# A change to a kernel

A Trainium2 kernel in raw Bass. Each change is traced through the code before it is run; then its result is given, and at the end why.

## The inputs

From the reference program:

~~~python
D_MODEL = 1024
BATCH = 1
SEQ = 1024
DEPTH = 1
DEC_BATCH = 8
DEC_SEQ = 16
PAST_LEN = 256
CHUNK = 64
Q_BLOCK = 128
RET_HEADS = 8
RET_HD = 64
FOX_HEADS = 8
FOX_HD = 64
D_RET = RET_HEADS * RET_HD
D_FOX = FOX_HEADS * FOX_HD
D_MIX = D_RET + D_FOX
IN_COLS = 4 * D_RET + 3 * D_FOX + FOX_HEADS
SPLITS = [D_RET, 2 * D_RET, 3 * D_RET, 4 * D_RET, 4 * D_RET + D_FOX, 4 * D_RET + 2 * D_FOX, 4 * D_RET + 3 * D_FOX]
ROPE_BASE = 10000.0
N_KEYS = 128
N_EXPERTS = N_KEYS * N_KEYS
PEER_HEADS = 8
PEER_DKEY = 256
PEER_HALF = PEER_DKEY // 2
PEER_TOPK = 16
PEER_BLOCK = 128
EPS = 1e-6
kernel_name = 'retention_fox_peer_streaming_step'
F32 = jnp.float32
_drawn_inputs = setup_inputs
def setup_inputs(seed: int = 0) -> dict:
    key = jax.random.key(seed)
    ks = jax.random.split(key, 20)
    nrm = jax.random.normal
    return {
        'x_prompt': nrm(ks[0], (BATCH, SEQ, D_MODEL), F32),
        'x_sample': nrm(ks[1], (DEC_BATCH, DEC_SEQ, D_MODEL), F32),
        'cache_fox_k': nrm(ks[2], (DEPTH, DEC_BATCH, PAST_LEN, FOX_HEADS, FOX_HD), F32),
        'cache_fox_v': nrm(ks[3], (DEPTH, DEC_BATCH, PAST_LEN, FOX_HEADS, FOX_HD), F32),
        'cache_fox_logf': jax.nn.log_sigmoid(2.0 + nrm(ks[4], (DEPTH, DEC_BATCH, PAST_LEN, FOX_HEADS), F32)),
        'state_ret': 0.5 * nrm(ks[5], (DEPTH, DEC_BATCH, RET_HEADS, RET_HD, RET_HD), F32),
        'norm1_g': 1.0 + 0.02 * nrm(ks[6], (DEPTH, D_MODEL), F32),
        'w_in': nrm(ks[7], (DEPTH, D_MODEL, IN_COLS), F32) * (D_MODEL ** -0.5),
        'b_f': 2.0 + 0.5 * nrm(ks[8], (DEPTH, FOX_HEADS), F32),
        'fox_qn_g': 1.0 + 0.02 * nrm(ks[9], (DEPTH, FOX_HEADS, FOX_HD), F32),
        'fox_kn_g': 1.0 + 0.02 * nrm(ks[10], (DEPTH, FOX_HEADS, FOX_HD), F32),
        'ret_out_g': 1.0 + 0.02 * nrm(ks[11], (DEPTH, RET_HEADS, RET_HD), F32),
        'fox_out_g': 1.0 + 0.02 * nrm(ks[12], (DEPTH, FOX_HEADS, FOX_HD), F32),
        'w_out': nrm(ks[13], (DEPTH, D_MIX, D_MODEL), F32) * (D_MIX ** -0.5),
        'norm2_g': 1.0 + 0.02 * nrm(ks[14], (DEPTH, D_MODEL), F32),
        'peer_wq': nrm(ks[15], (DEPTH, D_MODEL, PEER_HEADS * PEER_DKEY), F32) * (D_MODEL ** -0.5),
        'peer_keys': nrm(ks[16], (DEPTH, 2, PEER_HEADS, N_KEYS, PEER_HALF), F32) * (PEER_HALF ** -0.5),
        'peer_u': nrm(ks[17], (DEPTH, N_EXPERTS, D_MODEL), F32) * (D_MODEL ** -0.5),
        'peer_v': nrm(ks[18], (DEPTH, N_EXPERTS, D_MODEL), F32) * (PEER_HEADS ** -0.5),
    }
def setup_inputs(seed=0):
    import zlib
    import numpy as np
    out = dict(_drawn_inputs(seed))
    spreads = {}
    factors = {'fox_qn_g': 3.387,
     'fox_kn_g': 2.723,
     'ret_out_g': 12.222,
     'fox_out_g': 7.645,
     'norm2_g': 7.889}
    for name, (base, spread) in spreads.items():
        noise = np.random.default_rng([zlib.crc32(name.encode()), seed]).standard_normal(out[name].shape)
        drawn = base * np.exp(spread * noise) if base else spread * noise
        out[name] = __import__('jax').numpy.asarray(drawn.astype(out[name].dtype))
    for name, factor in factors.items():
        out[name] = (out[name] * factor).astype(out[name].dtype)
    return out
~~~

## The kernel

This version passes the check below. Parts that the changes do not touch are left out, as marked.

~~~python
import math
import numpy as np
import concourse.bass as bass
from concourse import mybir
from contextlib import ExitStack
F32 = mybir.dt.float32
BF16 = mybir.dt.bfloat16
U32 = mybir.dt.uint32
I32 = mybir.dt.int32
ALU = mybir.AluOpType
ACT = mybir.ActivationFunctionType
AX = mybir.AxisListType
P = 128
D = 1024
KC = D // P
NP_TOK, NB, NS, PAST = 1024, 8, 16, 256
TILES = (NP_TOK + NB * NS) // P
PT = NP_TOK // P
ST = PT
NH, HD = 8, 64
GW = NH * HD
PAIRS = NH // 2
EPS = 1e-6
# ... lines 24 to 26 left out
def emit(nc, a):
    ctx = ExitStack()
    with ctx:
        def sb(name, shape, dt=F32):
            return ctx.enter_context(nc.sbuf_tensor(name, shape, dt))
        def flat(name, n):
            return sb(name, [P, n])
        M = flat("M", 51488)
        Hreg, Wreg, Rreg = M[:, 0:9216], M[:, 9216:17408], M[:, 17408:35840]
# ... lines 36 to 38 left out
        hT = Hreg[:, :].rearrange("p (k n) -> p k n", k=KC)
        wbuf = Wreg[:, :].rearrange("p (s k c) -> p s k c", s=2, k=KC)
# ... lines 41 to 45 left out
        ident = sb("ident", [P, P])
# ... lines 47 to 59 left out
        nhalf = sb("nhalf", [P, NH])
        gain_fox = spare[:, 0:GW]
        grow = spare[:, GW:GW + D]
# ... lines 63 to 69 stand in the diff
        held = ctx.enter_context(nc.semaphore("held"))
        def after(engine, semaphore, value):
            engine.wait_ge(semaphore, value)
            engine.sem_inc(held, 1)
# ... lines 74 to 78 left out
        def program(body):
            phases.append(body)
            with ExitStack() as ph:
                def sem(name):
                    used.append(nc.alloc_semaphore(f"{name}_{len(phases)}"))
                    return used[-1]
                def ps(name, shape):
                    return ph.enter_context(nc.psum_tensor(f"{name}_{len(phases)}", shape, F32))
                block = ph.enter_context(nc.Block())
                body(block, sem, ps)
        def phase_norm(block, sem, ps):
# ... lines 90 to 151 left out
            def _(dve):
# ... lines 153 to 156 left out
                for t in range(TILES + 1):
                    if t < TILES:
# ... lines 159 to 161 left out
                        nc.vector.scalar_tensor_tensor(out=xs[:, t % 2, :], in0=xt[:, t, :],
                                                       scalar=small[:, 32 + t:33 + t], in1=grow1,
                                                       op0=ALU.mult, op1=ALU.mult).then_inc(xs_done, 1)
# ... lines 165 to 169 left out
            def _(pe):
                pe.wait_ge(const_in, n_const)
                for t in range(TILES):
# ... lines 173 to 176 left out
                    for k in range(KC):
                        last = nc.tensor.transpose(tp[2 * (t % 2) + k // 4][:, k % 4, :],
# ... lines 179 to 187 stand in the diff
                norder = {n: m for m, n in enumerate(normed)}
                w_in = [sem(f"w_in{i}") for i in range(2)]
# ... lines 190 to 207 left out
                def heads(ap):
                    return ap.rearrange("p (h d) -> p h d", h=NH)
# ... lines 210 to 254 left out
                def _(pe):
# ... lines 256 to 265 left out
                    if with_ff:
# ... lines 267 to 274 left out
                        for t in range(TILES):
# ... lines 276 to 282 stand in the diff
                        if n >= 3:
                            pe.wait_ge(z_free[n % 3], n // 3)
                        for k in range(KC):
# ... lines 286 to 292 stand in the diff
                            turn(n - 2)
                    for n in range(len(steps) - 2, len(steps)):
# ... lines 295 to 306 left out
                def _(act):
                    def evacuate(n):
# ... lines 309 to 312 left out
                        nc.scalar.copy(dst[:, :, t * P:(t + 1) * P], tp[m % 2][:, :, :]).then_inc(ev_done, 1)
# ... lines 314 to 357 left out
                def _(pool):
                    steps_done = 0
                    for m, n in enumerate(normed):
# ... lines 361 to 367 left out
                        ins = nc.gpsimd.tensor_tensor(small[:, 32 + o:40 + o], small[:, 16 + o:24 + o],
# ... lines 369 to 457 left out
        def phase_retention(block, sem, ps):
# ... lines 459 to 555 left out
            def _(dve):
# ... lines 557 to 581 left out
                def spread(h):
# ... lines 583 to 598 left out
            def _(act):
# ... lines 600 to 607 left out
                nc.scalar.copy(oT, opT[:, :, :]).then_inc(oTc, 1)
# ... lines 609 to 612 left out
        GT = TILES // GROUPS
        NR = 9
        def tiles_of(g):
            return [t for t in range(GT * g, GT * g + GT) if t < PT]
        FOX = [(g, h, t) for g in range(GROUPS) for h in range(NH) for t in tiles_of(g)]
# ... lines 618 to 625 stand in the diff
                held = [banks[b] for b in names if b in banks]
                for b in names:
                    banks[b] = (engine, name)
                return held
            def fox(g, n):
# ... lines 631 to 635 left out
                wait = [("sp", ("load", g)), ("sp", ("loadq", g))] if n == FIRST[g] else []
                old = [("act", ("foxs", g, n - 2))] if n - 2 >= FIRST[g] else []
                free = [("pe", ("foxp", g, n - 3))] if n - 3 >= FIRST[g] else []
                cb = [("sp", ("decay", g, h))] if h >= 2 else []
                add(rest, ("foxs", g, n),
                    pe=(0.2 + 0.35 * (t + 1), *wait, *bank("AB" if t >= 4 else "AB"[n % 2], "dve", ("foxs", g, n))),
                    dve=(0.25 + 0.125 * (t + 1), ("pe", ("foxs", g, n)), *old, *cb),
                    act=(0.3 + 0.11 * (t + 1), ("dve", ("foxs", g, n)), *free))
            def probs(g, n):
                t, nt = FOX[n][2], len(tiles_of(g))
                old = [("pe", ("foxv", g, n - 2))] if n - 2 >= FIRST[g] else []
# ... lines 647 to 652 left out
            def values(g, n):
# ... lines 654 to 659 left out
                if done % (2 * nt) == 0:
# ... lines 661 to 666 stand in the diff
                chosen = [("dve", ("rgate", g - 1, GT - 1))] if g else []
                if nt < GT:
# ... lines 669 to 671 left out
                    for b in range(NB + 1):
# ... lines 673 to 682 left out
                        add(rest, ("snorm", g, b), sp=(20.0, ("pe", ("sscore", g, b))),
                            dve=(0.7, ("act", ("sscore", g, b)), ("pe", ("skeys", g, b))))
# ... lines 685 to 691 stand in the diff
                        fox(g, n)
# ... lines 693 to 698 left out
                for i in range(GT):
                    old = [("dve", ("hsum", g, i - 1))] if i else []
# ... lines 701 to 710 left out
                for kind, i, *q in (s for tick in ticks for s in tick):
                    if kind == "hnorm":
                        add(rest, ("hnorm", g, i), dve=(1.4, ("pool", ("hpow", g))))
                    elif kind == "hturn":
                        old = [("pe", ("hmm", g, i - 2, 3))] if i >= 2 else []
                        add(rest, ("hturn", g, i), pe=(2.6, ("dve", ("hnorm", g, i)), *bank("AB", "act", ("hturn", g, i))),
                            act=(1.4, ("pe", ("hturn", g, i)), *old))
                    elif kind == "hmm":
                        c, half = divmod(q[0], 2)
# ... lines 720 to 726 left out
                for i in range(GT + 1):
                    if i < GT:
                        old = [("pe", ("hxt", g, i - 2))] if i >= 2 else []
                        add(rest, ("hxn", g, i), dve=(1.3, ("pool", ("hpow2", g)), *old))
                    if i >= 1:
                        j = i - 1
# ... lines 733 to 746 stand in the diff
                        add(rest, ("rq", g, i, 0), pe=(3.8, data, *last, *bank("AB"[i % 2], "act", ("rq", g, i, 1))))
                        add(rest, ("rq", g, i, 1), pe=(3.8,), act=(0.7, ("pe", ("rq", g, i, 1)), *old))
                    for p in range(5):
                        if i < n and p == 2:
                            old = [("pe", ("rscore", g, i - 2))] if i >= 2 else []
                            add(rest, ("rturn", g, i), pe=(1.4, ("act", ("rq", g, i, 1)), *bank("C", "act", ("rturn", g, i))),
                                act=(0.7, ("pe", ("rturn", g, i)), *old))
                        if i < n and p == 3:
                            old = [("dve", ("rtop", g, i - 2, 4))] if i >= 2 else []
# ... lines 756 to 759 left out
                for i in range(GT):
                    top = ("rtop", g, 4 * i + 3 if g == 0 else n - GT + i, 4)
                    for p in range(CAND):
                        add(choice, ("rcand", g, i, p), dve=(1.15, ("dve", top)))
# ... lines 764 to 770 stand in the diff
            engines = ("pe", "dve", "act", "pool", "sp")
            slack = {"pe": 2.5, "dve": 2.5, "act": 0.5, "pool": 2.0, "sp": 0.0}
            count = {"pe": 32 * TILES, "dve": P * TILES, "act": 32 * TILES, "pool": P * TILES, "sp": 3 * TILES}
            queue = {e: [[s for s in th if e in s[1]] for th in threads] for e in engines}
# ... lines 775 to 780 stand in the diff
                need = queue[e][th][at[e][th]][1][e][1]
# ... lines 782 to 813 left out
            while True:
# ... lines 815 to 834 left out
                if th is not None:
                    name, parts = queue[e][th][at[e][th]]
                    at[e][th] += 1
# ... lines 838 to 848 stand in the diff
                    if i % 4 == 3:
# ... lines 850 to 854 left out
                elif e == "pe":
                    free[e] = start + 3.0 + (2.0 if i % 32 in (28, 31) else 0.0)
# ... lines 857 to 862 stand in the diff
            ring = [M[:, 2 * i * D:2 * (i + 1) * D] for i in (4, 5, 6, 7, 8, 0, 1, 2, 3)]
            xrep = M[:, 18432:22528].rearrange("p (j d) -> p j d", j=4)
            xTn = M[:, 22528:23552].rearrange("p (k n) -> p k n", k=KC)
            xb = M[:, 23552:24576]
# ... lines 867 to 879 stand in the diff
                return M[:, o:o + 4096].rearrange("p (k c) -> p k c", k=KC)
            fq = M[:, 34304:35840].rearrange("p (r n) -> p r n", r=PAIRS)
# ... lines 882 to 885 left out
            S = M[:, S0:S0 + 10528]
# ... lines 887 to 889 left out
            pT = S[:, 7168:9216].rearrange("p (s j q) -> p s j q", s=2, j=8)
# ... lines 891 to 919 left out
            keys4 = M[:, 16384:18432].rearrange("p (s i n) -> p s i n", s=4, i=4)
# ... lines 921 to 928 stand in the diff
            gate = sb("gate", [P, P])
# ... lines 930 to 935 stand in the diff
            C, Dk = ps("c", [P, 512]), ps("d", [P, 512])
# ... lines 937 to 942 stand in the diff
            kv_in, fq_in, mix_in, cb_in = sem("kv_in"), sem("fq_in"), sem("mix_in"), [sem("cb_in0"), sem("cb_in1")]
            s_done, ttr_done, exp_done = sem("s_done"), sem("ttr_done"), sem("exp_done")
            ta_mm, tb_mm, pta, ptb, pv_done, ov_ev = (sem(x) for x in ("ta_mm", "tb_mm", "pta", "ptb", "pv_done", "ov_ev"))
            otr_mm, ofin, dlink, x_in = sem("otr_mm"), sem("ofin"), sem("dlink"), sem("x_in")
            sc_in, ck_in, cv_in = sem("sc_in"), [sem("ck_in0"), sem("ck_in1")], [sem("cv_in0"), sem("cv_in1")]
# ... lines 948 to 953 stand in the diff
            xsq, xrs, xn_done, xt_mm, xT_ev, xT_out = (sem(x) for x in ("xsq", "xrs", "xn_done", "xt_mm", "xT_ev", "xT_out"))
            wq_in, key_in = [sem(f"wq_in{b}") for b in range(4)], [sem(f"key_in{b}") for b in range(4)]
# ... lines 956 to 965 left out
            def _(sp):
                def load_decay(u):
                    g, h = u // NH, u % NH
                    w = (tiles_of(g)[-1] + 1) * P
                    sp.dma_start(cB[:, u % 2, 0:w], a["csd"][h:h + 1, 0:w].partition_broadcast(P)
                                 .rearrange("p a c -> p (a c)")).then_inc(cb_in[u % 2], 16)
# ... lines 972 to 990 stand in the diff
                        load_decay(NH * g)
                        load_decay(NH * g + 1)
                    elif kind == "loadq":
# ... lines 994 to 996 left out
                        sp.dma_start(fq, a["qts"][:, :, t0 * P:(t0 + GT) * P]).then_inc(fq_in, 16)
# ... lines 998 to 1009 stand in the diff
                        load_decay(NH * g + h)
                    elif kind == "sload":
                        sp.wait_ge(s_mm, 4 * GT * g)
                        sp.dma_start(kTs, a["kts"][:, :, NP_TOK:]).then_inc(sc_in, 16)
                        sp.dma_start(qs, a["qts"][:, :, NP_TOK:]).then_inc(sc_in, 16)
# ... lines 1015 to 1033 left out
                    elif kind == "hload":
                        sp.wait_ge(ofin, 4 * g + 4)
                        for i in range(GT):
                            t = GT * g + i
                            src = a["x_prompt"][0, t * P:(t + 1) * P, :] if t < PT else \
                                a["x_sample"].rearrange("b t d -> (b t) d")
# ... lines 1040 to 1048 stand in the diff
                        sp.dma_start(a["x1"][t], xt[:, arg[0], :]).then_inc(x1_out, 16)
                        if g and arg[0] == GT - 1:
                            sp.wait_ge(y_mm, 2 * t + 2)
                            load_wq(g, 0)
                            load_wq(g, 1)
                    elif kind == "hxt":
# ... lines 1055 to 1057 left out
                        if g and arg[0] == GT - 1:
                            for b in range(2):
                                sp.dma_start(keysT(g, b), a["keys_t"][:, 4 * b:4 * b + 4, :]).then_inc(key_in[b], 16)
                    elif kind == "rload":
                        b = arg[0] + 1
                        if 2 <= b < 4:
# ... lines 1064 to 1066 left out
                            sp.dma_start(keysT(g, b), a["keys_t"][:, 4 * b:4 * b + 4, :]).then_inc(key_in[b], 16)
# ... lines 1068 to 1097 left out
                        load_xTn(t + 1)
# ... lines 1099 to 1104 stand in the diff
                def rsqrt(lo, n, scale):
                    nc.gpsimd.tensor_scalar(small[:, lo + n:lo + 2 * n], small[:, lo:lo + n], scale, EPS,
                                            ALU.mult, ALU.add).then_inc(pstep, 1)
                    steps_done[0] += 1
# ... lines 1109 to 1115 stand in the diff
                            last = nc.gpsimd.tensor_tensor(small[:, 24 + 8 * i:32 + 8 * i], small[:, 24 + 8 * i:32 + 8 * i],
                                                           nhalf[:, :], ALU.pow)
                        last.then_inc(rs_done, 1)
                    elif kind == "hpow2":
                        pool.wait_ge(xsq, GT * g + GT)
                        rsqrt(48, GT, 1.0 / D)
                        nc.gpsimd.tensor_tensor(small[:, 51:54], small[:, 51:54], nhalf[:, 0:GT], ALU.pow).then_inc(xrs, 1)
# ... lines 1123 to 1132 left out
                nc.gpsimd.memset(ones0, 1.0).then_inc(ones_set, 1)
# ... lines 1134 to 1140 left out
            def _(act):
# ... lines 1142 to 1150 left out
                def copy_probs(n, second):
                    g, h, t = FOX[n]
                    if second:
                        act.wait_ge(tb_mm, WIDE[n + 1])
                        nc.scalar.copy(pT[:, n % 2, 4:t + 1, :], four(C)[:, 0:t - 3, :]).then_inc(ptb, 1)
                    else:
# ... lines 1157 to 1160 left out
                        nc.scalar.copy(pT[:, n % 2, 0:j, :], four(C)[:, 0:j, :]).then_inc(pta, 1)
                def copy_values(n):
                    g, h, t = FOX[n]
                    b0, u = 64 * (h % 2), 4 * g + h // 2
# ... lines 1165 to 1167 left out
                    nc.scalar.copy(oTs[b0:b0 + 64, u % 2, t - GT * g, :], Dk[b0:b0 + 64, 0:P]).then_inc(ov_ev, 1)
                def move_blocks(src, dst, sem_moved):
                    for b in range(4):
                        for j in range(4):
                            nc.scalar.copy(dst[32 * b:32 * b + 32, :, j],
# ... lines 1173 to 1179 stand in the diff
                    elif kind == "foxq":
# ... lines 1181 to 1294 left out
            def _(pe):
                held_by = {}
                def claim(banks, semaphore, value):
                    for b in banks:
                        if b in held_by:
                            pe.wait_ge(*held_by[b])
                        held_by[b] = (semaphore, value)
                def scores(n):
                    g, h, t = FOX[n]
                    b0, r, i, width = 64 * (h % 2), h // 2, t - GT * g, (t + 1) * P
                    if n == FIRST[g]:
                        pe.wait_ge(fq_in, 16 * (g + 1))
                        pe.wait_ge(kv_in, 32 * (g + 1))
                    if width <= 512:
                        claim("AB"[n % 2], ttr_done, n + 1)
                    else:
                        claim("AB", ttr_done, n + 1)
                    s = fox_bank(n)
# ... lines 1313 to 1319 stand in the diff
                    g, h, t = FOX[n]
# ... lines 1321 to 1328 left out
                def values(n):
                    g, h, t = FOX[n]
                    b0 = 64 * (h % 2)
                    pe.wait_ge(pta, n + 1)
# ... lines 1333 to 1344 stand in the diff
                    elif kind == "foxq":
                        turn_probs(arg[0], True)
# ... lines 1347 to 1352 stand in the diff
# ... lines 1353 to 1440 left out
                    elif kind == "rq":
                        i, half = 4 * GT * g + arg[0], arg[1]
# ... lines 1443 to 1459 left out
                    elif kind == "rscore":
# ... lines 1461 to 1463 left out
                        pe.wait_ge(key_in[b], 16 * (g + 1))
# ... lines 1465 to 1471 left out
                def replicate_x(t, j):
                    if j == 0:
                        pe.wait_ge(xTn_in, 16 * (t + 1))
                    for half in range(2):
# ... lines 1476 to 1482 left out
                                                        start=True, stop=True)
# ... lines 1484 to 1489 stand in the diff
                    for c in range(2):
# ... lines 1491 to 1507 left out
            def _(dve):
# ... lines 1509 to 1514 left out
                def dl(ins):
                    dlinks[0] += 1
                    ins.then_inc(dlink, 1)
                    dve.wait_ge(dlink, dlinks[0])
                def heads(ap):
                    return ap.rearrange("p (h d) -> p h d", h=NH)
# ... lines 1521 to 1545 left out
                def choose(g, tt):
# ... lines 1547 to 1601 left out
                    nc.vector.scalar_tensor_tensor(out=idxf, in0=sel[:, 0, :], scalar=float(NKEY),
                                                   in1=sel[:, 1, :], op0=ALU.mult, op1=ALU.add).then_inc(sel_done, 1)
                    nc.vector.tensor_tensor(ef, cval, bc(cval[:, :, 0:1], [P, PH, TOPK]), ALU.subtract
                                            ).then_inc(csub, 1)
# ... lines 1606 to 1612 stand in the diff
                        if t == GT * g:
# ... lines 1614 to 1621 left out
                    elif kind == "fout":
# ... lines 1623 to 1627 left out
                        nc.vector.tensor_tensor(mix[:, 0:nt, c:c + 2 * HD].rearrange("p i (a d) -> p i a d", a=2),
                                                C[:, 0:nt * P].rearrange("p (i a d) -> p i a d", i=nt, a=2),
                                                bc(inv[:, 0:nt, 2 * r:2 * r + 2].unsqueeze(3), [P, nt, 2, HD]),
                                                ALU.mult).then_inc(ofin, 1)
# ... lines 1632 to 1742 left out
                def finish(t):
                    dve.wait_ge(uv_free, 32 * (t + 1))
                    dve.wait_ge(xb_in, 16 * t + 16)
                    nc.vector.tensor_tensor(xb, yp[:, :], xb, ALU.add).then_inc(y_out, 1)
                dve.wait_ge(ones_set, 1)
                nc.vector.tensor_tensor_scan(out=csum0, data0=ones0, data1=lgfT0[:, 0:NP_TOK],
                                             initial=0.0, op0=ALU.mult, op1=ALU.add).then_inc(c_done, 1)
# ... lines 1750 to 1760 left out
                for step in due["dve"][P * TILES]:
# ... lines 1762 to 1770 stand in the diff
    f = np.float32
# ... lines 1772 to 1779 left out
    step = np.stack([n + 1.0, n % NS + 1.0])
# ... lines 1781 to 1809 left out
_DIRECT = ["x_prompt", "x_sample", "cache_fox_k", "cache_fox_v", "state_ret", "norm1_g", "w_in", "b_f", "fox_qn_g",
# ... lines 1811 to 1820 left out
    data = {n: np.ascontiguousarray(inputs[n]) for n in _DIRECT}
# ... lines 1822 to 1842 left out
~~~

## The check

Each version is built for the chip and then run in the instruction-level simulator with its race detector on. The run must end, and the outputs must be finite and agree with the reference within bounds. A version can fail by a data race, a semaphore race, a deadlock, NaN or inf, wrong values, a read of memory that it has not written, or a refusal by the build. The simulator fills memory that was never written with NaN and refuses most reads of bytes that still belong to an earlier tile.

## Change 1, to the kernel above

~~~diff
--- before.py
+++ after.py
@@ -63,7 +63,7 @@
         bfb = sb("bfb", [P, NH])
         ffw = sb("ffw", [P, KC, NH])
         lgf = sb("lgf", [P, TILES, NH])
-        lgfT = Hreg[0:NH, 7040:7040 + TILES * P]
+        lgfT = M[0:NH, 28160:28160 + TILES * P]
         small = sb("small", [P, 64])
         def bc(ap, shape):
             return ap.to_broadcast(shape)
@@ -179,9 +179,9 @@
                                                    xs[:, t % 2, k * P:(k + 1) * P], ident[:, :])
                     last.then_inc(tr_done, 1)
         RQ, RK, RV, RG, FQ, FK, FV = range(7)
-        def projection(groups):
+        def projection(groups, tiles):
             def body(block, sem, ps):
-                steps = [(g, t) for g in groups for t in range(TILES)]
+                steps = [(g, t) for g in groups for t in range(tiles[g])]
                 turned = [n for n, (g, _) in enumerate(steps) if g in (RQ, RK, FQ, FK)]
                 order = {n: m for m, n in enumerate(turned)}
                 normed = [n for n, (g, _) in enumerate(steps) if g in (RG, FQ, FK)]
@@ -276,7 +276,7 @@
                             last = nc.tensor.transpose(ffp[:, t, :], ffr[:, t * P:(t + 1) * P], ident[0:NH, 0:NH])
                         last.then_inc(ff_done, 1)
                     for n, (g, t) in enumerate(steps):
-                        gi = n // TILES
+                        gi = groups.index(g)
                         if t == 0 and g not in (RQ, RK):
                             pe.wait_ge(w_in[gi % 2], 16 * len([x for x in groups[gi % 2:gi + 1:2]
                                                                if x not in (RQ, RK)]))
@@ -286,7 +286,7 @@
                             last = nc.tensor.matmul(z[n % 3][:, :], hT[:, k, t * P:(t + 1) * P],
                                                     wbuf[:, gi % 2, k, :], start=(k == 0), stop=(k == KC - 1))
                         last.then_inc(z_done, 1)
-                        if t == TILES - 1:
+                        if t == tiles[g] - 1:
                             pe.wait_ge(z_done, n + 1)
                             pe.sem_inc(w_used, 1)
                         if n - 2 in order:
@@ -618,8 +618,10 @@
         FIRST = [FOX.index((g, 0, GT * g)) for g in range(GROUPS)] + [len(FOX)]
         WIDE = [sum(t >= 4 for _, _, t in FOX[:n]) for n in range(len(FOX) + 1)]
         CAND = 33
+        LATE = TILES - GT
+        PJ = 3 * LATE
         def front_steps():
-            rest, choice, banks = [], [], {}
+            rest, proj, choice, banks = [], [], [], {}
             def add(thread, name, **parts):
                 thread.append((name, {e: (p[0], list(p[1:])) for e, p in parts.items()}))
             def bank(names, engine, name):
@@ -661,6 +663,38 @@
                     r = done // (2 * nt) - 1
                     add(rest, ("fout", g, r), pe=(0.9, ("act", ("foxv", g, n)), *bank("C", "dve", ("fout", g, r))),
                         dve=(0.9, ("pe", ("fout", g, r))))
+            for j in range(PJ + 3):
+                if j < PJ:
+                    q, i = divmod(j, LATE)
+                    add(proj, ("pmm", 0, j, 0), pe=(3.8, ("sp", ("pload", 0, q)),
+                                                    *bank("YZ"[j % 2], *(("dve", ("pnrm", 0, j)) if q < 2 else ("act", ("pact", 0, j))))))
+                    add(proj, ("pmm", 0, j, 1), pe=(3.8,))
+                if j == 0:
+                    add(proj, ("pload", 0, 0), sp=(10.0,))
+                    add(proj, ("pload", 0, 1), sp=(16.0,))
+                if j == LATE:
+                    add(proj, ("pload", 0, 2), sp=(12.0, ("pe", ("pmm", 0, LATE - 1, 1)), ("dve", ("pnrm", 0, LATE - 1))))
+                if 1 <= j <= PJ:
+                    m = j - 1
+                    old = [("dve", ("psum", 0, m - 2))] if 2 <= m < 2 * LATE else []
+                    old += [("pe", ("pturn", 0, min(m - 2, 2 * LATE - 1)))] if m >= 2 * LATE else []
+                    old += [("sp", ("pnrm" if m - 2 < 2 * LATE else "pact", 0, m - 2))] if m >= 2 * LATE else []
+                    add(proj, ("pact", 0, m), sp=(4.0, ("act", ("pact", 0, m))), act=(0.7, ("pe", ("pmm", 0, m, 1)), *old))
+                    if m < 2 * LATE:
+                        old = [("pool", ("ppow", 0, m - 2))] if m >= 2 else []
+                        add(proj, ("psum", 0, m), dve=(0.7, ("act", ("pact", 0, m)), *old))
+                        old = [("dve", ("pnrm", 0, m - 2))] if m >= 2 else []
+                        add(proj, ("ppow", 0, m), pool=(2.5, ("dve", ("psum", 0, m)), *old))
+                        old = [("pe", ("pturn", 0, m - 2))] if m >= 2 else []
+                        old += [("sp", ("pnrm", 0, m - 2))] if m >= LATE + 2 else []
+                        add(proj, ("pnrm", 0, m), dve=(1.3, ("pool", ("ppow", 0, m)), *old), sp=(4.0, ("dve", ("pnrm", 0, m))))
+                if 2 <= j <= 2 * LATE + 1:
+                    m = j - 2
+                    old = [("sp", ("pturn", 0, m - 2))] if m >= 2 else []
+                    add(proj, ("pturn", 0, m), pe=(1.0, ("dve", ("pnrm", 0, m)), *bank("VW"[m % 2], "act", ("pturn", 0, m))),
+                        act=(0.7, ("pe", ("pturn", 0, m)), *old), sp=(4.0, ("act", ("pturn", 0, m))))
+            projected = [("pe", ("pmm", 0, PJ - 1, 1)), ("sp", ("pact", 0, PJ - 1)), ("sp", ("pturn", 0, 2 * LATE - 1)),
+                         ("sp", ("pnrm", 0, 2 * LATE - 1)), ("act", ("pact", 0, PJ - 1))]
             for g in range(GROUPS):
                 lo, hi, nt = FIRST[g], FIRST[g + 1], len(tiles_of(g))
                 routed = [("pe", ("rscore", g - 1, 4 * GT - 1))] if g else []
@@ -685,7 +719,7 @@
                     add(rest, ("sback", g), pe=(1.2, ("dve", ("sscore", g, NB)), *bank("A", "act", ("sback", g))),
                         act=(0.6, ("pe", ("sback", g))))
                     routed = [("act", ("sback", g))]
-                add(rest, ("load", g), sp=(40.0 if g else 12.0, *routed))
+                add(rest, ("load", g), sp=(40.0 if g else 8.0, *routed))
                 add(rest, ("loadq", g), sp=(15.0, *chosen))
                 for n in range(lo, hi + 3):
                     if n < hi:
@@ -733,14 +767,16 @@
                         add(rest, ("hxt", g, j), pe=(2.6, ("dve", ("hxn", g, j)), *bank("AB", "act", ("hxt", g, j))),
                             act=(1.4, ("pe", ("hxt", g, j))), sp=(6.0, ("act", ("hxt", g, j))))
                 n = 4 * GT
+                if g == 0:
+                    add(rest, ("wload", g), sp=(9.0, *projected, ("pe", ("hmm", g, GT - 1, 3))))
                 for i in range(n + 1):
                     if g == 0 and i == 2:
-                        add(rest, ("spread", g), pe=(5.0, ("sp", ("hxt", g, GT - 1))), act=(5.0, ("pe", ("spread", g))))
+                        add(rest, ("spread", g), pe=(5.0, ("sp", ("hxt", g, GT - 1)), *projected), act=(5.0, ("pe", ("spread", g))))
                     if i < n:
                         b = block_of(g, i)[0]
                         if g and i % GT == 0 and 1 <= i // GT < 3:
                             add(rest, ("rload", g, i // GT), sp=(30.0, ("pe", ("rscore", g, i - 1))))
-                        data = ("sp", ("hload" if g == 0 else "hadd" if b < 2 else "rload", g)
+                        data = ("sp", ("wload" if g == 0 else "hadd" if b < 2 else "rload", g)
                                 + (() if g == 0 else (GT - 1,) if b < 2 else (b - 1,)))
                         last = [("act", ("hxt", g, GT - 1))]
                         old = [("pe", ("rturn", g, i - 2))] if i >= 2 else []
@@ -764,7 +800,7 @@
                     add(choice, ("rexp", g, i), act=(4.6, ("dve", ("rcand", g, i, CAND - 1))))
                     add(choice, ("rgate", g, i), dve=(0.7, ("act", ("rexp", g, i))))
                     add(choice, ("rmove", g, i), act=(4.2, ("dve", ("rgate", g, i))))
-            return choice, rest
+            return rest, proj, choice
         def block_of(g, i):
             return (i % 4, i // 4) if g == 0 else (i // GT, i % GT)
         def deal(threads):
@@ -775,6 +811,10 @@
             at, free = {e: [0] * len(threads) for e in engines}, {e: 0.0 for e in engines}
             due, done, did = {e: [[] for _ in range(count[e] + 1)] for e in engines}, {}, {e: 0 for e in engines}
             landed, dots, tanh, freed = [], [], [], []
+            mbytes = {"pload": 2.1, "wload": 8.4, "pnrm": 0.2, "load": 4.0, "loadq": 0.8, "hload": 5.7, "hadd": 0.5, "hxt": 0.5,
+                      "rload": 2.4, "sload": 2.5, "sscore": 0.5, "snorm": 0.5, "decay": 0.5, "pturn": 0.3,
+                      "pact": 0.1}
+            backlog = 0.0
             def step_start(e, th):
                 if at[e][th] == len(queue[e][th]):
                     return None
@@ -838,11 +878,15 @@
                     due[e][i].append(name)
                     free[e] = start + (0.1 if e == "sp" else parts[e][0])
                     done[(e, name)] = start + parts[e][0]
+                    if e == "sp" and landed:
+                        backlog += 2.4 * (mbytes[name[0]] + (4.7 if name[0] in ("hadd", "hxt") and name[2] == GT - 1 else 0.0))
                     continue
                 did[e] += 1
                 if e == "pool":
                     free[e] = start + 1.25
-                    landed.append(max(start + 4.0, (landed[-1] if landed else 0.0) + 2.52))
+                    other = min(backlog, 2.52)
+                    backlog -= other
+                    landed.append(max(start + 4.0, (landed[-1] if landed else 0.0) + 2.52 + other))
                 elif e == "dve":
                     free[e] = start + 1.31 + (1.2 if i % P == 2 else 0.0)
                     dots.append(free[e])
@@ -857,6 +901,7 @@
                     freed.append(free[e])
                 else:
                     free[e] = start + 0.1
+                    backlog += 1.2
             assert all(at[e][th] == len(queue[e][th]) for e in engines for th in range(len(threads)))
             return due
         def phase_tail(block, sem, ps):
@@ -867,13 +912,21 @@
             idxH = M[:, 24576:25344].bitcast(I32).rearrange("p (t k j) -> p t k j", t=6, j=4)
             gateH = M[:, 25344:26112].rearrange("p (t k j) -> p t k j", t=6, j=4)
             W0 = 26112
-            kTg = M[:, W0:W0 + 4096].rearrange("p (r n) -> p r n", r=PAIRS)
-            vg = M[:, W0 + 4096:W0 + 8192].rearrange("p (t c) -> p t c", t=PT)
+            def kTg(g):
+                return M[:, 26624:28160].rearrange("p (r n) -> p r n", r=PAIRS) if g == 0 else \
+                    M[:, W0:W0 + 4096].rearrange("p (r n) -> p r n", r=PAIRS)
+            def vg(g):
+                o = W0 + 4096 if g else 31360
+                return M[:, o:o + 4096 if g else o + 1536].rearrange("p (t c) -> p t c", c=GW)
+            p_sq = [M[:, 17408 + GW * i:17408 + GW * (i + 1)] for i in range(2)]
+            p_work, p_gain = M[:, 32896:33408], [M[:, 33408:33920], M[:, 30208:30720]]
+            p_out = [M[:, 28160 + GW * i:28160 + GW * (i + 1)] for i in range(2)]
+            p_turn = [M[:, 29184 + GW * i:29184 + GW * (i + 1)] for i in range(2)]
             ck = M[:, W0:W0 + 2048].rearrange("p (s j c) -> p s j c", s=2, j=2)
             cv = M[:, W0 + 2048:W0 + 4096].rearrange("p (s j c) -> p s j c", s=2, j=2)
             vnew = M[0:NS, W0 + 4096:W0 + 8192].rearrange("p (b c) -> p b c", b=NB)
             def wout(g):
-                o = W0 if g else 8192
+                o = W0 if g else 18432
                 return M[:, o:o + 8192].rearrange("p (k c) -> p k c", k=KC)
             def wq(g, b):
                 o = 4096 * b if g == 0 and b < 2 else W0 + 4096 * (b % 2)
@@ -921,8 +974,8 @@
             def keysT(g, b):
                 return keys2[:, b % 2] if g else keys4[:, b]
             sq = spare[:, GW + D:]
-            lgfT0 = M[0:NH, 7040:7040 + TILES * P]
-            ones0, csum0 = M[0:NH, 16384:17408], M[0:NH, 17408:18432]
+            lgfT0 = M[0:NH, 28160:28160 + TILES * P]
+            ones0, csum0 = M[0:NH, 29312:30336], M[0:NH, 30336:31360]
             strips = sb("strips", [P, 2, 4, 32])
             dots = sb("dots", [P, 2, P])
             gel = sb("gel", [P, 2, 4, 4])
@@ -930,6 +983,7 @@
             exg = sb("exg", [P, 4, 32])
             e32 = sb("e32", [P, 32])
             mins = sb("mins", [P, 4])
+            psm = sb("psm", [P, 2, 2 * NH])
             lsum = sb("lsum", [P, GT, NH])
             inv = sb("inv", [P, GT, NH])
             AB = ps("ab", [P, 2 * 512])
@@ -937,6 +991,8 @@
             EF = ps("ef", [P, 2, 512])
             yp = ps("yp", [P, D])
             half_ab = [AB[:, 0:512], AB[:, 512:1024]]
+            def p_bank(j):
+                return yp[:, 512 * (j % 2):512 * (j % 2) + 512]
             def four(bank):
                 return bank.rearrange("p (a b) -> p a b", a=4)
             ones_set, cs_out, c_done, lf_out = sem("ones_set"), sem("cs_out"), sem("c_done"), sem("lf_out")
@@ -948,6 +1004,10 @@
             qb_done, kt_mm, kt_ev, ss_done = (sem(x) for x in ("qb_done", "kt_mm", "kt_ev", "ss_done"))
             smin, sexp, spn, st_mm, st_ev = (sem(x) for x in ("smin", "sexp", "spn", "st_mm", "st_ev"))
             so_mm, so_ev, fT_mm, fT_ev = (sem(x) for x in ("so_mm", "so_ev", "fT_mm", "fT_ev"))
+            pw_in, pg_in = [sem("pw_in0"), sem("pw_in1")], sem("pg_in")
+            pz, pzd, psq, pss, prs = (sem(x) for x in ("pz", "pzd", "psq", "pss", "prs"))
+            pnd, ptr, pte, pva = (sem(x) for x in ("pnd", "ptr", "pte", "pva"))
+            pt_out, pk_out, pv_out = sem("pt_out"), sem("pk_out"), sem("pv_out")
             w_in, g2_in = [sem(f"w_in{k}") for k in range(KC)], sem("g2_in")
             sq_done, hs_done, pstep, rs_done, mix_done = (sem(x) for x in ("sq_done", "hs_done", "pstep", "rs_done", "mix_done"))
             t_mm, m_ev, y_mm, x1_add, x1_out = (sem(x) for x in ("t_mm", "m_ev", "y_mm", "x1_add", "x1_out"))
@@ -972,19 +1032,59 @@
                 def load_wq(g, b):
                     sp.dma_start(wq(g, b), a["peer_wq"][0, :, 512 * b:512 * b + 512].rearrange("(k p) c -> p k c", p=P)
                                  ).then_inc(wq_in[b], 16)
+                def rows(name, t):
+                    return a[name + "_p"][0, 0, t * P:(t + 1) * P].rearrange("n h d -> n (h d)") if t < PT else \
+                        a[name + "_s"][0].rearrange("b n h d -> (b n) (h d)")
                 def load_wout(g):
                     for k in range(KC):
                         sp.dma_start(wout(g)[:, k, :], a["w_out"][0, k * P:(k + 1) * P, :]).then_inc(w_in[k], 16)
                 def front(step):
                     kind, g, arg = step[0], step[1], step[2:]
-                    if kind == "load":
+                    if kind == "pload":
+                        q = arg[0]
+                        if q == 2:
+                            sp.wait_ge(pz, LATE)
+                        sp.dma_start(wbuf[:, q % 2], a["w_in"][0, :, (FQ + q) * GW:(FQ + q + 1) * GW]
+                                     .rearrange("(k p) c -> p k c", p=P)).then_inc(pw_in[q % 2], 16)
+                        if q == 1:
+                            sp.wait_ge(cs_out, 16)
+                        if q < 2:
+                            sp.dma_start(p_gain[q], a[("fox_qn_g", "fox_kn_g")[q]].rearrange("a h d -> a (h d)")
+                                         .partition_broadcast(P).rearrange("p a c -> p (a c)")).then_inc(pg_in, 16)
+                    elif kind == "pnrm" and arg[0] >= LATE:
+                        sp.wait_ge(pnd, arg[0] + 1)
+                        sp.dma_start(rows("new_fox_k", GT + arg[0] - LATE), p_out[arg[0] % 2]).then_inc(pk_out, 16)
+                    elif kind == "pturn":
+                        m = arg[0]
+                        t = GT + m % LATE
+                        sp.wait_ge(pte, m + 1)
+                        sp.dma_start(a["qts" if m < LATE else "kts"][:, :, t * P:(t + 1) * P],
+                                     p_turn[m % 2].rearrange("p (r n) -> p r n", r=PAIRS)).then_inc(pt_out, 16)
+                    elif kind == "pact" and arg[0] >= 2 * LATE:
+                        f = arg[0] - 2 * LATE
+                        sp.wait_ge(pva, f + 1)
+                        sp.dma_start(rows("new_fox_v", GT + f), p_out[f % 2]).then_inc(pv_out, 16)
+                    elif kind == "wload":
+                        sp.wait_ge(pz, PJ)
+                        load_wq(0, 0)
+                        for b in range(4):
+                            sp.dma_start(keysT(0, b), a["keys_t"][:, 4 * b:4 * b + 4, :]).then_inc(key_in[b], 16)
+                        load_wq(0, 1)
+                        sp.wait_ge(pt_out, 32 * LATE)
+                        sp.wait_ge(pk_out, 16 * LATE)
+                        sp.wait_ge(pv_out, 16 * LATE)
+                        sp.wait_ge(ofin, 4)
+                        sp.wait_ge(y_mm, 2 * GT)
+                        load_wq(0, 2)
+                        load_wq(0, 3)
+                    elif kind == "load":
                         w = (tiles_of(g)[-1] + 1) * P
                         if g:
                             sp.wait_ge(s_mm, 4 * GT * g)
                         if len(tiles_of(g)) < GT:
                             sp.wait_ge(fT_ev, 1)
-                        sp.dma_start(kTg[:, :, 0:w], a["kts"][:, :, 0:w]).then_inc(kv_in, 16)
-                        sp.dma_start(vg[:, 0:w // P, :], a["new_fox_v_p"][0, 0, 0:w]
+                        sp.dma_start(kTg(g)[:, :, 0:w], a["kts"][:, :, 0:w]).then_inc(kv_in, 16)
+                        sp.dma_start(vg(g)[:, 0:w // P, :], a["new_fox_v_p"][0, 0, 0:w]
                                      .rearrange("(t p) h d -> p t (h d)", p=P)).then_inc(kv_in, 16)
                         if g == 0:
                             sp.wait_ge(cs_out, 16)
@@ -998,12 +1098,7 @@
                         sp.dma_start(mix[:, :, 0:GW], a["rets"][t0:t0 + GT].rearrange("t p c -> p t c")
                                      ).then_inc(mix_in, 16)
                         if g == 0:
-                            sp.wait_ge(lf_out, 16)
                             load_wout(0)
-                            load_wq(0, 0)
-                            load_wq(0, 1)
-                            for b in range(4):
-                                sp.dma_start(keysT(0, b), a["keys_t"][:, 4 * b:4 * b + 4, :]).then_inc(key_in[b], 16)
                     elif kind == "decay":
                         h = arg[0]
                         sp.wait_ge(ttr_done, FIRST[g] + (h - 1) * len(tiles_of(g)))
@@ -1040,9 +1135,6 @@
                             sp.dma_start(xt[:, i, :], src).then_inc(x_in, 16)
                         if g:
                             load_wout(g)
-                        else:
-                            load_wq(0, 2)
-                            load_wq(0, 3)
                     elif kind == "hadd":
                         t = GT * g + arg[0]
                         sp.wait_ge(x1_add, 2 * t + 2)
@@ -1099,6 +1191,8 @@
                 sp.wait_ge(y_out, TILES)
                 sp.dma_start(a["y_sample"].rearrange("b t d -> (b t) d"), xb).then_inc(out_done, 16)
                 sp.wait_ge(out_done, 16 * TILES)
+                sp.wait_ge(pk_out, 16 * LATE)
+                sp.wait_ge(pv_out, 16 * LATE)
             @block.gpsimd
             def _(pool):
                 steps_done = [0]
@@ -1109,7 +1203,21 @@
                     pool.wait_ge(pstep, steps_done[0])
                 def front(step):
                     kind, g = step[0], step[1]
-                    if kind == "hpow":
+                    if kind == "ppow":
+                        d = step[2]
+                        ss = psm[:, d % 2]
+                        pool.wait_ge(pss, d + 1)
+                        nc.gpsimd.tensor_scalar(ss[:, 8:16], ss[:, 0:8], 1.0 / HD, EPS, ALU.mult, ALU.add).then_inc(pstep, 1)
+                        steps_done[0] += 1
+                        pool.wait_ge(pstep, steps_done[0])
+                        last = nc.gpsimd.tensor_tensor(ss[:, 8:16], ss[:, 8:16], nhalf[:, :], ALU.pow)
+                        if d < LATE:
+                            last.then_inc(pstep, 1)
+                            steps_done[0] += 1
+                            pool.wait_ge(pstep, steps_done[0])
+                            last = nc.gpsimd.tensor_scalar(ss[:, 8:16], ss[:, 8:16], -(HD ** -0.5), None, ALU.mult)
+                        last.then_inc(prs, 1)
+                    elif kind == "hpow":
                         pool.wait_ge(hs_done, GT * g + GT)
                         rsqrt(0, 24, 1.0 / HD)
                         for i in range(GT):
@@ -1173,7 +1281,27 @@
                                            src[32 * j:32 * j + 32, 32 * b:32 * b + 32]).then_inc(sem_moved, 1)
                 def front(step):
                     kind, g, arg = step[0], step[1], step[2:]
-                    if kind == "foxs":
+                    if kind == "pact":
+                        j, f = arg[0], arg[0] - 2 * LATE
+                        act.wait_ge(pz, j + 1)
+                        if f < 0:
+                            if j >= 2:
+                                act.wait_ge(pss, j - 1)
+                            nc.scalar.activation(p_sq[j % 2], p_bank(j), ACT.Square).then_inc(psq, 1)
+                        else:
+                            if f < 2:
+                                act.wait_ge(ptr, 2 * LATE - 1 + f)
+                                act.wait_ge(pk_out, 16 * (LATE - 1 + f))
+                            else:
+                                act.wait_ge(pv_out, 16 * (f - 1))
+                            nc.scalar.copy(p_out[f % 2], p_bank(j)).then_inc(pva, 1)
+                    elif kind == "pturn":
+                        m = arg[0]
+                        act.wait_ge(ptr, m + 1)
+                        if m >= 2:
+                            act.wait_ge(pt_out, 16 * (m - 1))
+                        nc.scalar.copy(p_turn[m % 2], EF[:, m % 2, :]).then_inc(pte, 1)
+                    elif kind == "foxs":
                         exp_scores(arg[0])
                     elif kind == "foxp":
                         copy_probs(arg[0], False)
@@ -1313,7 +1441,7 @@
                     for c in range(0, width, 512):
                         w = min(512, width - c)
                         nc.tensor.matmul(s[:, c:c + w], fq[b0:b0 + 64, r, i * P:(i + 1) * P],
-                                         kTg[b0:b0 + 64, r, c:c + w], start=True, stop=c + w < width)
+                                         kTg(g)[b0:b0 + 64, r, c:c + w], start=True, stop=c + w < width)
                     nc.tensor.matmul(s[:, t * P:width], identb[:, :], maskq[:, :], start=False, stop=True
                                      ).then_inc(s_done, 1)
                 def turn_probs(n, second):
@@ -1333,12 +1461,34 @@
                     pe.wait_ge(ptb, WIDE[n + 1])
                     claim("D", ov_ev, n + 1)
                     for j in range(t + 1):
-                        last = nc.tensor.matmul(Dk[b0:b0 + 64, 0:P], vg[:, j, h * HD:(h + 1) * HD], pT[:, n % 2, j, :],
+                        last = nc.tensor.matmul(Dk[b0:b0 + 64, 0:P], vg(g)[:, j, h * HD:(h + 1) * HD], pT[:, n % 2, j, :],
                                                 start=(j == 0), stop=(j == t))
                     last.then_inc(pv_done, 1)
                 def front(step):
                     kind, g, arg = step[0], step[1], step[2:]
-                    if kind == "foxs":
+                    if kind == "pmm":
+                        j, half = arg
+                        q, i = divmod(j, LATE)
+                        if half == 0:
+                            pe.wait_ge(pw_in[q % 2], 16 * (q // 2 + 1))
+                            if q < 2:
+                                claim("YZ"[j % 2], pzd, j + 1)
+                            else:
+                                claim("YZ"[j % 2], pva, j - 2 * LATE + 1)
+                        for k in range(4 * half, 4 * half + 4):
+                            last = nc.tensor.matmul(p_bank(j), hT[:, k, (GT + i) * P:(GT + i + 1) * P],
+                                                    wbuf[:, q % 2, k, :], start=(k == 0), stop=(k == KC - 1))
+                        if half:
+                            last.then_inc(pz, 1)
+                    elif kind == "pturn":
+                        m = arg[0]
+                        pe.wait_ge(pnd, m + 1)
+                        claim("VW"[m % 2], pte, m + 1)
+                        for r in range(PAIRS):
+                            last = nc.tensor.transpose(EF[:, m % 2, r * P:(r + 1) * P], p_out[m % 2][:, r * P:(r + 1) * P],
+                                                       ident[:, :])
+                        last.then_inc(ptr, 1)
+                    elif kind == "foxs":
                         scores(arg[0])
                     elif kind == "foxp":
                         turn_probs(arg[0], False)
@@ -1347,6 +1497,7 @@
                     elif kind == "foxv":
                         values(arg[0])
                     elif kind == "spread":
+                        pe.wait_ge(pte, 2 * LATE)
                         for j in range(4):
                             replicate_x(0, j)
                     elif kind == "fout":
@@ -1484,6 +1635,8 @@
                         last.then_inc(rep_mm, 1)
                 def add_v(t, k):
                     n = 32 * t + k
+                    if k == 0 and t == 0:
+                        pe.wait_ge(pva, LATE)
                     if k == 0 and t >= 1:
                         pe.wait_ge(y_out, t)
                     pe.wait_ge(strip_done, n + 1)
@@ -1606,7 +1759,28 @@
                 chosen = {}
                 def front(step):
                     kind, g, arg = step[0], step[1], step[2:]
-                    if kind == "foxs":
+                    if kind == "psum":
+                        d = arg[0]
+                        dve.wait_ge(psq, d + 1)
+                        if d >= 2:
+                            dve.wait_ge(prs, d - 1)
+                        nc.vector.tensor_reduce(psm[:, d % 2, 0:8], heads(p_sq[d % 2]), AX.X, ALU.add).then_inc(pss, 1)
+                    elif kind == "pnrm":
+                        j = arg[0]
+                        dve.wait_ge(prs, j + 1)
+                        dl(nc.vector.tensor_tensor(heads(p_work), heads(p_bank(j)),
+                                                   bc(psm[:, j % 2, 8:16].unsqueeze(2), [P, NH, HD]), ALU.mult))
+                        dve.sem_inc(pzd, 1)
+                        if j == 0:
+                            dve.wait_ge(pg_in, 32)
+                            dve.wait_ge(cs_out, 16)
+                            dve.wait_ge(lf_out, 16)
+                        if j >= 2:
+                            dve.wait_ge(ptr, j - 1)
+                        if j >= LATE + 2:
+                            dve.wait_ge(pk_out, 16 * (j - LATE - 1))
+                        nc.vector.tensor_tensor(p_out[j % 2], p_work, p_gain[j // LATE], ALU.mult).then_inc(pnd, 1)
+                    elif kind == "foxs":
                         n = arg[0]
                         _, h, t = FOX[n]
                         u, w = NH * g + h, (t + 1) * P
@@ -1762,9 +1936,10 @@
                     front(step)
                 finish(TILES - 1)
         program(phase_norm)
-        program(projection([RQ, RK, RV]))
+        FIRST_TILES = TILES // 3
+        program(projection([RQ, RK, RV], [TILES] * 3))
         program(phase_retention)
-        program(projection([RG, FQ, FK, FV]))
+        program(projection([RG, FQ, FK, FV], [0] * 3 + [TILES] + [FIRST_TILES] * 3))
         recycle()
         program(phase_tail)
 def shape_constants():
~~~

### Trace

1. Hunks in order.
 - `lgfT` moves to M 28160:29312.
 - `projection` takes per-group tile counts, with `gi = groups.index(g)`.
 - `front_steps` gains a `proj` thread and `wload`.
 - The `load` cost, `rq`/`spread` dependencies and thread order change. `deal` gains `mbytes` and `backlog`.
 - In the tail, kTg/vg become functions, `p_*` buffers are added, wout(0) goes to 18432:26624, and lgfT0, ones0 and csum0 move.
 - `psm` and `p_bank` are added, with semaphores pw_in, pg_in, pz, pzd, psq, pss, prs, pnd, ptr, pte, pva, pt_out, pk_out and pv_out.
 - SP, Pool, ACT, PE and DVE gain steps. `spread` and `add_v` gain waits.
 - The last projection does 3 tiles of FQ, FK and FV.

2. Constants: TILES = 9. `small[:, 51:54]` beside `nhalf[:, 0:GT]` gives GT = 3, so LATE = 6 and PJ = 18. j 0..5 is q, 6..11 is k, 12..17 is v. `[0]*3 + [TILES] + [FIRST_TILES]*3`, indexed by g, gives RG 9 tiles and FQ/FK/FV 3 each. The first call gives 9 for groups 0..2. Tiles 3..8 are left to `(GT + i)`, i = 0..5: every tile once. `w_used` fires on the last tile of each group. Hidden uses of TILES in that body are left out.

3. Map of M for the early tail. hT 0:9216, wbuf 9216:17408, p_sq 17408:18432, wout(0) 18432:26624, kTg(0) 26624:28160 (4 × 384), p_out 28160:29184, p_turn 29184:30208, p_gain[1] 30208:30720, vg(0) 31360:32896 (3 × 512), p_work 32896:33408, p_gain[0] 33408:33920, fq from 34304. Temporary tenants are lgfT0 28160:29312, ones0 29312:30336 and csum0 30336:31360. Real overlaps are p_out, p_turn and p_gain[1] over those three.

4. Can p_out hit lgfT0 while it is read? DVE at j = 0 waits `cs_out, 16` and `lf_out, 16` before its first p_out write. The old code overwrote that buffer with wq(0,1) after the same two waits, so no later reader existed. p_turn is written by ACT after `ptr`, which follows `pnd`, hence also after them. The p_gain[1] load is issued after `sp.wait_ge(cs_out, 16)`; the cs_out data come from the scan, so ones0 and csum0 are finished. Closed. The lgfT producer in the projection phase and its neighbours in Rreg are left out.

5. Weights. Loads q = 0 and 1 fill the two wbuf slots. q = 2 reloads slot 0 after `pz >= 6`, when PE has finished j = 5. PE at j = 12 waits pw_in[0] >= 32. The first load's 16 was fully consumed before that second issue, so this count is unambiguous. `pg_in` is waited at its total, 32.

6. PSUM yp. j = 0 and 1 take Y and Z; j = 2 waits pzd >= 1. pzd is a `dve.sem_inc` after `dl` has waited for the reading instruction's completion, and ACT's square is earlier through psq, pss, prs. j = 12 waits pzd >= 11, j = 13 pzd >= 12, j = 14 pva >= 1, j = 17 pva >= 4. ACT and DVE never read one bank together: DVE starts j only after psq for j, and ACT's next bank is the other. The halves k 0..3 and 4..7 set start only at k = 0, and nothing else writes that bank between. The stream's first write to yp waits pva >= 6. Closed.

7. EF. Transposes m use bank m%2, claimed on pte; m = 2 waits pte >= 1. `spread` waits pte >= 12 before reusing EF. Closed.

8. psm. DVE psum d rewrites columns 0:8 after prs >= d-1, so Pool finished d-2. Pool rewrites 8:16 after pss >= d+1; could pnrm d-2 still read it? DVE's thread order is psum0, pnrm0, psum1, pnrm1, and each pnrm waits dlink after reading psm, so pss d+1 implies it. Pool's own chain waits pstep between operations. p_work: its read-after-write waits on dlink; its next write follows prs, which needs a later DVE psum. p_sq: ACT waits pss >= j-1. Closed.

9. p_out reuse. j = 2 waits ptr >= 1. j = 8 waits ptr >= 7 and pk_out >= 16; j = 11 waits pk_out >= 64, five being issued by then. ACT f = 0 writes p_out[0]: ptr >= 11, pk_out >= 80, so j = 10 is finished. f = 1: ptr >= 12, pk_out >= 96. f = 2: pv_out >= 16. The counts match the slots.

10. Can a different DMA meet pk_out >= 16 at j = 8? SP issues the j = 7 store after pnd >= 8, already reached, so both stores may be in flight on one semaphore. The Trainium skill's DMA page says counts of two such DMAs can mix. The same holds for pt_out (`16 * (m - 1)`) and pv_out. The loads use parity pairs; the stores do not. Timewise, tiles are about 8 µs apart by the model costs while the store is 256 KiB, so the earlier one is normally long finished. The hazard stays possible, and is not closed by a code line.

11. wload. `pz >= 18` frees hT and wbuf for wq(0,0), wq(0,1) and keys4. keys4 also covers p_sq: PE's j = 13 waited pzd >= 12, which follows the last reduce. wq(0,2) at 26112:30208 touches wout(0)'s tail, kTg(0), p_out and p_turn: waits y_mm >= 6, ofin >= 4, pt_out 192, pk_out 96, pv_out 96, all totals. wq(0,3) touches vg(0), p_work and the gains: pt_out 192 implies all pnrm finished, ofin 4 the value matmuls. Closed. Stream ring slots over hT/wbuf start after idx is chosen, which follows rq and hence wload.

12. wout(0) over xrep, xTn, xb, idxH and gateH: these are filled from x1 normalised or chosen, after the output matmuls of group 0. x1_add follows y_mm, and xTn follows xT_ev. The load_xTn lines are left out.

13. load and loadq of g = 1 read qts for tiles 3..5, and kts and new_fox_v_p for tiles 0..5. SP passed wload's three totals earlier in its own order. g = 0 reads only tiles 0..2, from the earlier block. The final sp waits cover pk_out and pv_out.

14. Deadlock. Model dependencies against real waits: pact f = 0 lists pturn 10, SP pnrm 10; pturn lists SP pturn m-2; pmm lists pload. pnrm 0 needs pload 1, missing from the model, yet SP's proj queue has it second with no dependency; its cs_out wait rests on the scan before the DVE front. `load` for g = 0 has the same wait. Closed. SP's `pnrm` with arg < 6 and `pact` with arg < 12 fall through the printed elifs harmlessly.

15. Values. q gets ms^-0.5 times -(64^-0.5), k only ms^-0.5, v is copied. EF chunk r is the transpose of two heads, matching [P, PAIRS, tokens]. Operands: Pool touches only psm and nhalf, both in SBUF; DVE takes one PSUM input; PSUM writes are fp32. psm adds 128 bytes; the SBUF and semaphore totals cannot be formed.

16. No printed line gives a certain failure. The riskiest new accesses are wq(0,2)/wq(0,3), closed by `sp.wait_ge(y_mm, 2 * GT)` with the four waits above it. The remaining danger is the shared store counters of step 10, ranked above hidden Rreg overlap in the projection phase. The forecast is a pass, with a semaphore race as the alternative.

Verdict before the run: it passes the check (chance of passing: 70 in 100).

### Result

The version failed with a semaphore race.

~~~text
SemaphoreRace: Activation (I-6714) waits for semaphore $153 pt_out_5 >= 32, which can be met by SP (I-2312) (incremented it to 32) and also by SP (I-2314) (incremented it to 48): on hardware the wait may pass after either.
~~~

## Trying a fix

Step 10 found this. Activation's `act.wait_ge(pt_out, 16 * (m - 1))` with 32 is turn m = 3, whose store 1 shares `pt_out` with store 2, the likely increment to 48. `pk_out` and `pv_out` carry the same slip. Each needs one counter per buffer slot.

~~~diff
--- before.py
+++ after.py
@@ -1008,5 +1008,5 @@
             pz, pzd, psq, pss, prs = (sem(x) for x in ("pz", "pzd", "psq", "pss", "prs"))
             pnd, ptr, pte, pva = (sem(x) for x in ("pnd", "ptr", "pte", "pva"))
-            pt_out, pk_out, pv_out = sem("pt_out"), sem("pk_out"), sem("pv_out")
+            pt_out, pk_out, pv_out = ([sem(f"{x}{i}") for i in range(2)] for x in ("pt_out", "pk_out", "pv_out"))
             w_in, g2_in = [sem(f"w_in{k}") for k in range(KC)], sem("g2_in")
             sq_done, hs_done, pstep, rs_done, mix_done = (sem(x) for x in ("sq_done", "hs_done", "pstep", "rs_done", "mix_done"))
@@ -1054,5 +1054,5 @@
                     elif kind == "pnrm" and arg[0] >= LATE:
                         sp.wait_ge(pnd, arg[0] + 1)
-                        sp.dma_start(rows("new_fox_k", GT + arg[0] - LATE), p_out[arg[0] % 2]).then_inc(pk_out, 16)
+                        sp.dma_start(rows("new_fox_k", GT + arg[0] - LATE), p_out[arg[0] % 2]).then_inc(pk_out[arg[0] % 2], 16)
                     elif kind == "pturn":
                         m = arg[0]
@@ -1060,9 +1060,9 @@
                         sp.wait_ge(pte, m + 1)
                         sp.dma_start(a["qts" if m < LATE else "kts"][:, :, t * P:(t + 1) * P],
-                                     p_turn[m % 2].rearrange("p (r n) -> p r n", r=PAIRS)).then_inc(pt_out, 16)
+                                     p_turn[m % 2].rearrange("p (r n) -> p r n", r=PAIRS)).then_inc(pt_out[m % 2], 16)
                     elif kind == "pact" and arg[0] >= 2 * LATE:
                         f = arg[0] - 2 * LATE
                         sp.wait_ge(pva, f + 1)
-                        sp.dma_start(rows("new_fox_v", GT + f), p_out[f % 2]).then_inc(pv_out, 16)
+                        sp.dma_start(rows("new_fox_v", GT + f), p_out[f % 2]).then_inc(pv_out[f % 2], 16)
                     elif kind == "wload":
                         sp.wait_ge(pz, PJ)
@@ -1071,7 +1071,8 @@
                             sp.dma_start(keysT(0, b), a["keys_t"][:, 4 * b:4 * b + 4, :]).then_inc(key_in[b], 16)
                         load_wq(0, 1)
-                        sp.wait_ge(pt_out, 32 * LATE)
-                        sp.wait_ge(pk_out, 16 * LATE)
-                        sp.wait_ge(pv_out, 16 * LATE)
+                        for i in range(2):
+                            sp.wait_ge(pt_out[i], 16 * LATE)
+                            sp.wait_ge(pk_out[i], 8 * LATE)
+                            sp.wait_ge(pv_out[i], 8 * LATE)
                         sp.wait_ge(ofin, 4)
                         sp.wait_ge(y_mm, 2 * GT)
@@ -1192,6 +1193,7 @@
                 sp.dma_start(a["y_sample"].rearrange("b t d -> (b t) d"), xb).then_inc(out_done, 16)
                 sp.wait_ge(out_done, 16 * TILES)
-                sp.wait_ge(pk_out, 16 * LATE)
-                sp.wait_ge(pv_out, 16 * LATE)
+                for i in range(2):
+                    sp.wait_ge(pk_out[i], 8 * LATE)
+                    sp.wait_ge(pv_out[i], 8 * LATE)
             @block.gpsimd
             def _(pool):
@@ -1292,7 +1294,7 @@
                             if f < 2:
                                 act.wait_ge(ptr, 2 * LATE - 1 + f)
-                                act.wait_ge(pk_out, 16 * (LATE - 1 + f))
+                                act.wait_ge(pk_out[f % 2], 8 * LATE)
                             else:
-                                act.wait_ge(pv_out, 16 * (f - 1))
+                                act.wait_ge(pv_out[f % 2], 16 * (f // 2))
                             nc.scalar.copy(p_out[f % 2], p_bank(j)).then_inc(pva, 1)
                     elif kind == "pturn":
@@ -1300,5 +1302,5 @@
                         act.wait_ge(ptr, m + 1)
                         if m >= 2:
-                            act.wait_ge(pt_out, 16 * (m - 1))
+                            act.wait_ge(pt_out[m % 2], 16 * (m // 2))
                         nc.scalar.copy(p_turn[m % 2], EF[:, m % 2, :]).then_inc(pte, 1)
                     elif kind == "foxs":
@@ -1779,5 +1781,5 @@
                             dve.wait_ge(ptr, j - 1)
                         if j >= LATE + 2:
-                            dve.wait_ge(pk_out, 16 * (j - LATE - 1))
+                            dve.wait_ge(pk_out[j % 2], 16 * ((j - LATE) // 2))
                         nc.vector.tensor_tensor(p_out[j % 2], p_work, p_gain[j // LATE], ALU.mult).then_inc(pnd, 1)
                     elif kind == "foxs":
~~~

On each slot's counter the next store follows the refill, and the refill follows the wait for the previous store, so no uncounted increment can meet a wait. The totals are 96 per `pt_out` slot and 48 per `pk_out` and `pv_out` slot. Three more semaphores are needed; their total cannot be formed, but the message's $153 suggests room below 256. A later race or wrong value hidden by this early stop is the larger risk. Chance of passing: 77 in 100.

The patched version passed the check.

The run confirms that the build accepts three more semaphores and that the check finds no second fault. The patched version was not run on a chip. The patch cures the fault: each slot's next store follows the wait on its own counter, while the other slot's store may still be in flight. No part of the change is given up. The run tested the `pt_out`, `pk_out` and `pv_out` hunks only together.

## Why change 1 failed

Where DMAs share a semaphore, an increment that a wait did not count is safe only if it is ordered after the wait or after the increments that the wait counted. The Trainium skill's DMA page gives the ground: a DMA's engines finish independently, so two DMAs in flight must not share a partially counted semaphore. Before the change this block had none of these stores.

A chip could be harmed: ACT could overwrite `p_turn[1]` while store 1 still reads it, corrupting `qts`. Not run.

The trace in hindsight. Step 10 reached the fault and misjudged it. It noted "both stores may be in flight on one semaphore" and extended this to `pt_out`, then discounted it because "the earlier one is normally long finished". That rests on model costs. The check asks whether anything orders the increments, and the step itself said that no code line did. Step 16 then set it below a pass.

Counting the stores that can be issued at turn m = 3 would have settled it: three can be, and together they exceed the wait.

Step 9 is also false where it says "The counts match the slots". At j = 11 the wait is 64 with five stores issued. At f = 0, "pk_out >= 80, so j = 10 is finished" does not follow, because the sixth store may already add its part.

The waits for totals in step 11 (192, 96, 96) are sound, as no further store can contribute. The patched version keeps them as totals per slot.

To carry over. When a change adds DMAs that share a semaphore, compare each wait for a partial count with the DMAs that can already be issued at that point. If an increment that the wait does not count is ordered neither after the wait nor after the increments that it counts, take it as a semaphore race whatever the expected timing. One semaphore per slot is one way to give that order, where each slot's next DMA follows the wait for its previous one.
